# A change to a kernel

A Trainium2 kernel in raw Bass. Each change is traced through the code before it is run; then its result is given, and at the end why.

## The inputs

From the reference program:

~~~python
D_MODEL = 1024
BATCH = 1
SEQ = 256
DEPTH = 4
N_MIXERS = 3
N_GDN = (DEPTH + 2) // 3
N_SB = (DEPTH + 1) // 3
N_DSA = DEPTH // 3
D_FF = 2816
NORM_EPS = 1e-6
ROPE_THETA = 500000.0
Q_BLOCK = 128
GDN_HEADS = 8
GDN_HEAD_DIM = 128
GDN_DIM = GDN_HEADS * GDN_HEAD_DIM
GDN_CONV = 4
GDN_CHUNK = 64
GDN_IN = 4 * GDN_DIM + 2 * GDN_HEADS
SB_HEADS = 8
SB_HEAD_DIM = 128
SB_DIM = SB_HEADS * SB_HEAD_DIM
DSA_HEADS = 8
DSA_Q_RANK = 384
DSA_KV_RANK = 256
DSA_ROPE_DIM = 32
DSA_NOPE_DIM = 96
DSA_QK_DIM = DSA_ROPE_DIM + DSA_NOPE_DIM
DSA_V_DIM = 128
DSA_IDX_HEADS = 8
DSA_IDX_DIM = 64
DSA_TOPK_MAX = 256
DSA_IN = DSA_Q_RANK + DSA_KV_RANK + DSA_ROPE_DIM + DSA_IDX_DIM + DSA_IDX_HEADS
DEPTH_2 = 2
GRID_W = 64
CTX_LEN = 256
HEAD_DIM = 64
NA_HEADS = D_MODEL // 2 // HEAD_DIM
NA_WIN_ROWS = 8
NA_WIN_COLS = 16
DIFF_HEAD_DIM = 64
DIFF_V_DIM = 2 * DIFF_HEAD_DIM
DIFF_HEADS = D_MODEL // 2 // DIFF_V_DIM
NA_WIDTH = NA_HEADS * HEAD_DIM
DIFF_V_WIDTH = DIFF_HEADS * DIFF_V_DIM
def setup_inputs(seed=0):
    out = dict(first_inputs(seed))
    for name, value in second_inputs(seed + 1).items():
        if name != "x":
            out[name + "_2"] = value
    return out
def setup_inputs(seed=0):
    import zlib
    import numpy as np
    out = dict(_drawn_inputs(seed))
    spreads = {}
    factors = {'dsa_ckv_norm': 7.393, 'na_rpb_2': 5.021}
    for name, (base, spread) in spreads.items():
        noise = np.random.default_rng([zlib.crc32(name.encode()), seed]).standard_normal(out[name].shape)
        drawn = base * np.exp(spread * noise) if base else spread * noise
        out[name] = jnp.asarray(drawn.astype(out[name].dtype))
    for name, factor in factors.items():
        out[name] = (out[name] * factor).astype(out[name].dtype)
    return out
~~~

## The kernel

This version passes the check below. Parts that the changes do not touch are left out, as marked.

~~~python
from contextlib import ExitStack
import numpy as np
import concourse.bass as bass
from concourse import mybir
F32, F32R = mybir.dt.float32, mybir.dt.float32r
ALU, ACT, AX = mybir.AluOpType, mybir.ActivationFunctionType, mybir.AxisListType
P = 128
T = 256
D = 1024
KC = D // P
F = 2816
STEPS = F // 256
SLOTS = 3
PW = KC * 256
BANKS = 4
EPS = 1e-6
HEADS = 8
HD = 128
NB = 2 * T
# ... lines 20 to 22 left out
    ops = []
# ... lines 24 to 41 left out
INSIDE = dict(rows="ffn2_0", mod="ffn2_3", final_norm="b0_ctx")
# ... lines 43 to 46 left out
ROWS_IN = ("ffn1_0", "ffn2_0")
# ... lines 48 to 57 left out
UPDATES = ("ffn", "gdn", "sb", "dsa", "attn", "conv", "final")
# ... lines 59 to 73 left out
    for half in range(2):
# ... lines 75 to 99 left out
def dsa_uses():
    u = ["p0", "p1", "p2", "p3", "n1", "n2", "kr", "wt", "qi0", "qi1", "ri0", "ri1", "q0", "q1", "q2", "q3"]
    u += [f"lg{n}" for n in range(HEADS)] + [f"k{p}" for p in range(4)] + [f"v{p}" for p in range(4)] + [f"rq{p}" for p in range(4)]
    for n in range(HEADS + 2):
        u += [f"a{n}"] * (n < HEADS) + [f"t{n - 1}"] * (1 <= n <= HEADS) + [f"o{n - 2}"] * (n >= 2)
    return u
def dsa_pieces():
# ... lines 107 to 118 stand in the diff
        u += [f"t{n - 1}"] * (1 <= n <= len(UNITS)) + [f"o{n - 2}"] * (n >= 2)
        if n == SUBLN:
            u += ["dn0", "dn1"]
    return u
def attn_pieces():
    return {label: k for k, label in enumerate(CTX_PROJ + LAT_PROJ)}
MIXER_USES["attn"], PIECES_OF["attn"] = attn_uses, attn_pieces
def conv_uses():
    return ["row0", "row1"] + [f"{n}{p}" for p in range(4) for n in ("cg", "hh", "bg")]
# ... lines 128 to 165 left out
    ns = u = 0
    starts, use = [], {}
    for kind, name, prm in ops:
        starts.append(dict(ns=ns, u=u))
        for label in bank_uses(kind, prm):
# ... lines 171 to 173 left out
    return starts, use, dict(ns=ns, u=u)
class Chain:
    def __init__(self, eng, sem):
        self.eng, self.sem, self.n, self.at = eng, sem, 0, lambda c: c
    def mark(self, ins):
        ins.then_inc(self.sem, 1)
        self.n += 1
    def wait(self):
        self.eng.wait_ge(self.sem, self.at(self.n))
    def link(self, ins):
        self.mark(ins)
        self.wait()
def build(nc, wts, vec_d, const_d, x_d, c_d, bias_d, mods_d, rows_d, out, ops):
    starts, use, total = schedule(ops)
    with ExitStack() as ctx:
        def sb(name, shape, dt=F32):
            return ctx.enter_context(nc.sbuf_tensor(name, shape, dt))
        def sem(name):
            return ctx.enter_context(nc.semaphore(name))
        raw = sb("raw", [P, SLOTS, PW])
        w_hi = sb("w_hi", [P, SLOTS, PW], F32R)
        w_lo = sb("w_lo", [P, SLOTS, PW], F32R)
# ... lines 196 to 198 left out
        h_hi = sb("h_hi", [P, KC, T], F32R)
        h_lo = sb("h_lo", [P, KC, T], F32R)
# ... lines 201 to 210 left out
        acc = ctx.enter_context(nc.psum_tensor("acc", [P, BANKS, NB], F32))
# ... lines 212 to 217 left out
        def cst(name, a=0, b=None):
            at, w = CONST[name]
            return const[:, at + a:at + (w if b is None else b)]
# ... lines 221 to 231 left out
        shifted = area(10240, 16, P)
# ... lines 233 to 249 left out
        n_q, n_k, n_v = area(0, 4, T), area(1024, 4, NB), area(3072, 4, NB)
        f_q, f_k, f_v = area(5120, 4, T), area(6144, 4, NB), area(8192, 4, NB)
# ... lines 252 to 259 left out
        lo_ready = sem("lo_ready")
        w_used = sem("w_used")
        filled = sem("filled")
        taken = sem("taken")
        side_taken = sem("side_taken")
# ... lines 265 to 270 left out
        turned = sem("turned")
        n_hi_ready = sem("n_hi_ready")
        n_lo_ready = sem("n_lo_ready")
# ... lines 274 to 289 left out
        def stage(name):
            if name not in named:
                named[name] = sem(name)
            return named[name]
        def before(i, what):
            if what == "h":
                return sum(H_SPLIT[k] for k, _, _ in ops[:i])
            if what == "h_written":
                return sum(H_WRITTEN[k] for k, _, _ in ops[:i])
            if what == "norm":
                return sum(norms(k) for k, _, _ in ops[:i])
            if what == "turn":
                return sum(TURNS[k] for k, _, _ in ops[:i])
            if what == "xn":
                return 2 * sum(TURNS[k] for k, _, p in ops[:i] if not late(k, p))
            if what == "acc":
                return sum(ACC_FULL[k] for k, _, _ in ops[:i])
            if what == "ffn":
                return sum(k == "ffn" for k, _, _ in ops[:i])
            if what == "x":
                return 4 * sum(k in UPDATES and p.get("x") == "x" for k, _, p in ops[:i])
            if what == "c":
                return 4 * sum(k in UPDATES and p.get("x") == "c" for k, _, p in ops[:i])
            if what == "gdn_ops":
                return sum(k == "gdn" for k, _, _ in ops[:i])
            if what in PIECES:
                return sum(k == what for k, _, _ in ops[:i])
            raise KeyError(what)
# ... lines 318 to 332 left out
        def stat_of(i, nth=0):
            return stat[:, (before(i, "norm") + nth) % 2, :]
        def turned_bank(i, t, half, nth=0):
            return 4 * (before(i, "turn") + nth) + 2 * t + half + 1
        def tok(t):
            return slice(t * P, (t + 1) * P)
# ... lines 339 to 341 left out
        def scale_cols(prm, k):
            if "a" in prm:
                return col(prm["a"], k), None
            w = 0 if prm["x"] == "x" else 1
            j = 3 * prm["s"] * KC + k
            return der[:, prm["l"], w, j + KC:j + KC + 1], der[:, prm["l"], w, j:j + 1]
# ... lines 348 to 351 left out
        for (name, label), u in use.items():
# ... lines 353 to 389 left out
        def _(pe):
# ... lines 391 to 394 left out
            def products(o, l_h, l_l, r_h, r_l, first, last):
                nc.tensor.matmul(o, l_h, r_h, start=first, stop=False, skip_group_check=True)
                nc.tensor.matmul(o, l_h, r_l, start=False, stop=False, skip_group_check=True)
                return nc.tensor.matmul(o, l_l, r_h, start=False, stop=last, skip_group_check=True)
# ... lines 399 to 420 left out
            def turn(i, t, half, nth=0, src=None):
# ... lines 422 to 429 left out
                else:
                    pe.wait_ge(xn_ready, before(i, "xn") + 2 * nth + t + 1)
                    v = h_tok
                    if opens(i) == "ready" and not nth:
                        last = [k for k in range(i) if ops[k][0] in UPDATES and ops[k][1] not in INSIDE][-1]
# ... lines 435 to 551 left out
            def out_part(i, ns, h_at, n, t, wait=False, qs=range(4)):
                kh, half = n // 2, n % 2
                pe.wait_ge(lo_ready, ns + n + 1)
                for q in qs:
                    k, s, w = 4 * kh + q, (ns + n) % SLOTS, slice(q * NB, (q + 1) * NB)
                    if wait:
                        pe.wait_ge(h_lo_ready, h_at + k + 1)
                    m = products(acc[:, 2 * t + half, :], h_hi[:, k, tok(t)], h_lo[:, k, tok(t)], w_hi[:, s, w], w_lo[:, s, w], k == 0, k == KC - 1)
                return m
# ... lines 561 to 565 left out
            def out_second(i, ns, h_at):
                nxt = follower(i)
                out_part(i, ns, h_at, 2, 0, wait=True).then_inc(acc_full, 1)
                out_part(i, ns, h_at, 3, 0).then_inc(acc_full, 1)
                early = nxt and opens(nxt) != "norm"
                if early:
                    turn(nxt, 0, 0)
                out_part(i, ns, h_at, 2, 1).then_inc(w_used, 1)
                if early:
                    turn(nxt, 0, 1)
                out_part(i, ns, h_at, 3, 1).then_inc(w_used, 1)
                if nxt and not early:
                    turn(nxt, 0, 0)
                    turn(nxt, 0, 1)
            def out_proj(i, ns, h_at):
                out_first(i, ns, h_at)
                out_second(i, ns, h_at)
            def gdn(i, name, prm):
                ns, g = starts[i]["ns"], before(i, "gdn_ops")
                h0, a0 = before(i, "h"), 16 * before(i, "gdn_ops")
                put = lambda label: bank(use[name, label])
                mm, tr = nc.tensor.matmul, nc.tensor.transpose
                held = lambda label: pe.wait_ge(taken, use[name, label] + 1)
                nl = len(LEVELS)
                def side(f, part):
                    pe.wait_ge(lo_ready, ns + 1 + f + 1)
                    if f >= BANKS and part == 0:
                        pe.wait_ge(side_taken, a0 + f - BANKS + 1)
                    o, s = acc[:, f % BANKS, :], (ns + 1 + f) % SLOTS
                    for q in range(4 * part, 4 * part + 4):
                        for b in range(2):
                            c0 = q * 256 + b * P
                            m = products(o[:, b * T:(b + 1) * T], w_hi[:, s, c0:c0 + P], w_lo[:, s, c0:c0 + P],
                                         h_hi[:, q, :], h_lo[:, q, :], q == 0 and b == 0, q == KC - 1)
                    if part == 1:
                        m.then_inc(w_used, 1)
# ... lines 602 to 716 left out
                def with_out(at):
                    part = lambda *a, **kw: out_part(i, ns + 17, h0, *a, **kw)
# ... lines 719 to 727 left out
                    elif at == 5:
                        part(1, 1).then_inc(w_used, 1)
# ... lines 730 to 739 left out
            def sb(i, name, prm):
                ns, h0, e = starts[i]["ns"], before(i, "h"), HEADS * before(i, "sb")
                put = lambda label: bank(use[name, label])
                mm = nc.tensor.matmul
# ... lines 744 to 749 left out
                for n in range(HEADS + 2):
                    if n < HEADS:
                        o = put(f"z{n}")
                        mm(o[:, 0:T], s_k[:, n, 0:P], s_q[:, n, :], start=True, stop=True)
                        mm(o[:, T:T + P], s_k[:, n, P:T], s_q[:, n, P:T], start=True, stop=True).then_inc(filled, 1)
                    if 1 <= n <= HEADS:
# ... lines 756 to 759 left out
                        mm(o[:, P:T], cst("ones"), sp[:, T:T + P], start=False, stop=True, skip_group_check=True).then_inc(filled, 1)
# ... lines 761 to 764 left out
            def dsa(i, name, prm):
                ns, h0 = starts[i]["ns"], before(i, "h")
                put = lambda label: bank(use[name, label])
                held = lambda label: pe.wait_ge(taken, use[name, label] + 1)
                mm, tr = nc.tensor.matmul, nc.tensor.transpose
# ... lines 770 to 779 left out
                mm(put("n2")[:, 0:T], cst("half_ones"), h[:, 6, :], start=True, stop=True).then_inc(filled, 1)
# ... lines 781 to 783 left out
                mm(o[:, T:NB], cst("rope_i"), d_c[:, 6, :], start=True, stop=True).then_inc(filled, 1)
# ... lines 785 to 788 left out
                def grouped(ns, kc, k0, width, labels, h_at=None, along_=False):
                    pe.wait_ge(lo_ready, ns + 1)
                    s = ns % SLOTS
                    for gi, label in enumerate(labels):
# ... lines 793 to 805 left out
                        m.then_inc(w_used if gi == len(labels) - 1 else filled, 1)
                grouped(ns + 4, 3, 0, 512, ["qi0", "qi1"], h_at=h0)
                for p in range(2):
                    held(f"qi{p}")
                    mm(put(f"ri{p}"), cst("rope_i"), d_qi[:, 2 * p:2 * p + 2, :], start=True, stop=True).then_inc(filled, 1)
# ... lines 811 to 813 left out
                for n in range(HEADS):
# ... lines 815 to 817 left out
                    mm(o[:, P:BLK], q[:, P:T], k, start=True, stop=True).then_inc(filled, 1)
                pe.wait_ge(h_lo_ready, h0 + 5)
                grouped(ns + 7, 2, 3, D, [f"k{p}" for p in range(4)])
                grouped(ns + 8, 2, 3, D, [f"v{p}" for p in range(4)], along_=True)
                for p in range(4):
                    mm(put(f"rq{p}"), cst("rope_q"), d_q[:, 2 * p:2 * p + 2, :], start=True, stop=True).then_inc(filled, 1)
                pe.wait_ge(stage("dsa_rot"), 7)
                for n in range(HEADS + 2):
                    if n < HEADS:
                        o = put(f"a{n}")
                        mm(o[:, 0:P], d_q[:, n, 0:P], d_k[:, n, 0:P], start=True, stop=True)
                        mm(o[:, P:BLK], d_q[:, n, P:T], d_k[:, n, :], start=True, stop=True).then_inc(filled, 1)
# ... lines 830 to 839 left out
            def attn(i, name, prm):
                ns, h0 = starts[i]["ns"], before(i, "h")
                put = lambda label: bank(use[name, label])
                held = lambda label: pe.wait_ge(taken, use[name, label] + 1)
                mm, tr = nc.tensor.matmul, nc.tensor.transpose
                def project(q, label, n_at=None):
                    if label[0] == "v":
                        along(ns + q, put(label))
                    else:
                        across(ns + q, put(label), n_at=n_at)
                n0 = 4 * before(i, "turn")
                gate_rows(i, name, prm)
                turn_all(i)
                for q, label in enumerate(CTX_PROJ):
# ... lines 854 to 869 stand in the diff
                        for m, label in enumerate((f"s{n}", f"r{n}")):
                            r = slice(64 * m, 64 * m + 64)
# ... lines 872 to 882 stand in the diff
                        for b in range(4):
                            m = tr(o[:, b * P:(b + 1) * P], a_p[:, (n - 1) % 3, b * P:(b + 1) * P], cst("ident"))
                        m.then_inc(filled, 1)
                    if n >= 2:
                        held(f"t{n - 2}")
                        kind, hd, t = UNITS[n - 2]
                        o = put(f"o{n - 2}")
                        if kind == "near":
                            o, v, w = o[64 * (hd % 2):64 * (hd % 2) + 64, :], n_v, slice(64 * hd, 64 * hd + 64)
                        else:
                            v, w = f_v, slice(P * hd, P * hd + P)
                        for b in range(4):
                            m = mm(o[:, 0:P], v[:, b, w], a_pt[:, (n - 2) % 2, b * P:(b + 1) * P], start=(b == 0), stop=(b == 3))
                        m.then_inc(filled, 1)
                    if n == SUBLN:
# ... lines 898 to 904 stand in the diff
                turn_all(i)
                for p in range(4):
                    for k, n in enumerate(("cg", "hh", "bg")):
                        across(ns + 3 * p + k, bank(use[name, f"{n}{p}"]), n_at=4 * before(i, "turn") if p == k == 0 else None)
                out_proj(i, ns + 12, h0)
            pe.wait_ge(loaded, 16 * LOADS)
            for i, (kind, name, prm) in enumerate(ops):
                if name not in INSIDE:
                    dict(ffn=ffn, final=final, gdn=gdn, sb=sb, dsa=dsa, attn=attn, conv=conv)[kind](i, name, prm)
        @block.scalar
        def _(act):
            steps = Chain(act, act_steps)
            nc.scalar.preload_act_table_set("natural_log_exp_and_others")
            def fn(o, i, f, **kw):
                return nc.scalar.activation(o, i, f, **kw)
            def hi(ns):
                act.wait_ge(landed[ns % SLOTS], 16 * (ns // SLOTS + 1))
                if ns >= SLOTS:
                    act.wait_ge(w_used, ns - SLOTS + 1)
                fn(w_hi[:, ns % SLOTS, :], raw[:, ns % SLOTS, :], ACT.Copy).then_inc(hi_ready, 1)
            done = [0]
            def split_to(ns):
                while done[0] <= min(ns, total["ns"] - 1):
                    hi(done[0])
                    done[0] += 1
# ... lines 930 to 932 left out
            def statistics(i, nth=0, src=None, halves=(0, 1)):
                xs, ready, count = src or stream(i)
                st = stat_of(i, nth)
                if xs is c and not count:
                    act.wait_ge(c_loaded, 16)
                for t in halves:
                    if count:
                        act.wait_ge(ready, count - 2 + 2 * t)
# ... lines 941 to 946 stand in the diff
                for b in range(4):
                    k = 4 * half + b
                    a, shift = scale_cols(prm, k)
                    v = acc[:, 2 * t + half, b * P:(b + 1) * P]
                    if shift is None:
                        m = fn(h_hi[:, k, tok(t)], v, ACT.Copy, scale=a)
                    else:
                        steps.mark(fn(shifted[:, 8 * t + k, :], v, ACT.Identity, scale=a, bias=shift))
                if shift is not None:
                    steps.wait()
                    m = fn(h_hi[:, 4 * half:4 * half + 4, tok(t)], shifted[:, 8 * t + 4 * half:8 * t + 4 * half + 4, :], ACT.Copy)
                m.then_inc(n_hi_ready, 1)
            def turned_high_all(i, nth=0, prm=None):
                for t in range(2):
                    for half in range(2):
                        turned_high(i, t, half, nth, prm)
            def gate_rows(i, name):
                for r in range(2):
# ... lines 965 to 967 left out
                    fn(row[:, r * NB:(r + 1) * NB], wrk[:, u % BANKS, :], ACT.Copy).then_inc(taken, 1)
            def h_high(h0, w0, ks=range(KC)):
                for k in ks:
                    act.wait_ge(h_ready, w0 + k + 1)
                    fn(h_hi[:, k, :], h[:, k, :], ACT.Copy).then_inc(h_hi_ready, 1)
# ... lines 973 to 980 left out
            def ffn(i, name, prm):
# ... lines 982 to 1003 left out
                def hid_high(s):
                    wait_full(act, name, f"t{s}")
                    fn(hid_hi[:, s % 2, :, :], wrk[:, use[name, f"t{s}"] % BANKS, :].rearrange("p (a b) -> p a b", b=T), ACT.Copy).then_inc(hid_hi_ready, 1)
                jobs = mod_jobs(name) if name in MOD_OPS else []
                first = 2 if name in ROWS_IN else 1
# ... lines 1009 to 1043 left out
            def rows(i, name):
                if before(i, "h_written"):
                    act.wait_ge(h_ready, before(i, "h_written"))
                for r in range(4):
# ... lines 1048 to 1050 left out
                    fn(m_rows[:, r // 2, (r % 2) * NB:(r % 2 + 1) * NB], wrk[:, u % BANKS, :], ACT.Copy).then_inc(taken, 1)
            def final(i, name, prm):
                statistics(i)
            def gdn(i, name, prm):
# ... lines 1055 to 1063 left out
                fn(rstd[0:8, T:NB], b[0:8, 0:T], ACT.Identity, bias=col(f"gdn_dt_bias{j}")[0:8]).then_inc(taken, 1)
# ... lines 1065 to 1069 left out
                steps.wait()
                nc.scalar.preload_act_table_set("silu_and_others")
                a0 = 16 * g
                wq = lambda p, b, tap: col(f"gdn_conv{j}", tap * 24 + 2 * p + b)
                dst = (g_q, g_k, g_v)
# ... lines 1075 to 1161 left out
                def silu_gate(lv):
# ... lines 1163 to 1165 left out
                    elif lv < 3:
                        n = HALF * (lv - 1)
                        act.wait_ge(side_taken, a0 + 16)
# ... lines 1169 to 1214 left out
            def sb(i, name, prm):
                ns, h0 = starts[i]["ns"], before(i, "h")
# ... lines 1217 to 1219 left out
                for n in range(HEADS + 2):
                    if n < HEADS:
# ... lines 1222 to 1227 left out
                        fn(l, l, ACT.Ln, bias=1.0).then_inc(stage("sb_l"), 1)
# ... lines 1229 to 1232 left out
                    if n >= 2:
                        act.wait_ge(taken, use[name, f"o{n - 2}"] + 1)
                        fn(h_hi[:, n - 2, :], h[:, n - 2, :], ACT.Copy).then_inc(h_hi_ready, 1)
                split_to(ns + 16)
            def dsa(i, name, prm):
                ns, h0 = starts[i]["ns"], before(i, "h")
                bk = lambda label: wrk[:, use[name, label] % BANKS, :]
                full = lambda label: wait_full(act, name, label)
                held = lambda label: act.wait_ge(taken, use[name, label] + 1)
# ... lines 1242 to 1248 left out
                fn(rstd[:, T:NB], bk("n1")[:, T:NB], ACT.Ln, scale=1.0 / 256, bias=EPS).then_inc(taken, 1)
                held("n1")
                fn(rstd[:], rstd[:], ACT.Exp, scale=-0.5).then_inc(stage("dsa_rr"), 1)
                full("n2")
                frees(use[name, "n2"])
                fn(d_r, bk("n2")[:, 0:T], ACT.Ln, scale=1.0 / 64, bias=EPS).then_inc(taken, 1)
                held("n2")
                fn(d_r, d_r, ACT.Exp, scale=-0.5).then_inc(stage("dsa_rr"), 1)
# ... lines 1257 to 1267 left out
                for n in range(HEADS + 2):
# ... lines 1269 to 1277 left out
                    if 1 <= n <= HEADS:
# ... lines 1279 to 1282 left out
                        fn(d_pt[:, (n - 1) % 2, :], bk(f"t{n - 1}")[:, 0:BLK], ACT.Copy).then_inc(taken, 1)
                    if n >= 2:
                        held(f"o{n - 2}")
                        fn(h_hi[:, n - 2, :], h[:, n - 2, :], ACT.Copy).then_inc(h_hi_ready, 1)
                split_to(ns + 13)
            def attn(i, name, prm):
                ns, h0 = starts[i]["ns"], before(i, "h")
                bk = lambda label: wrk[:, use[name, label] % BANKS, :]
                full = lambda label: wait_full(act, name, label)
                split_to(ns + 1)
                turned_high_all(i, prm=dict(prm, x="c"))
                gate_rows(i, name)
# ... lines 1295 to 1306 stand in the diff
                        act.wait_ge(stage("at_max"), n + 1)
                        if n >= 2:
                            act.wait_ge(stage("at_p"), n - 1)
                        frees(use[name, f"s{n}"])
                        fn(a_p[:, n % 3, :], bk(f"s{n}"), ACT.Exp, bias=small[:, st:st + 1],
                           accum_out=small[:, st + 2:st + 3]).then_inc(taken, 1)
                        if n < NDIFF:
                            fn(a_p1[:, n % 2, :], bk(f"r{n}"), ACT.Exp, bias=small[:, st + 1:st + 2],
                               accum_out=small[:, st + 3:st + 4]).then_inc(taken, 1)
                    if 1 <= n <= len(UNITS):
                        full(f"t{n - 1}")
                        frees(use[name, f"t{n - 1}"])
# ... lines 1319 to 1324 stand in the diff
                    if n == SUBLN:
                        for g in range(2):
                            full(f"dn{g}")
                            frees(use[name, f"dn{g}"])
                            fn(f_rr[:, g * NB:(g + 1) * NB], bk(f"dn{g}"), ACT.Ln, scale=1.0 / P, bias=EPS).then_inc(taken, 1)
                        act.wait_ge(taken, use[name, "dn1"] + 1)
                        fn(f_rr, f_rr, ACT.Exp, scale=-0.5).then_inc(stage("at_rr"), 1)
                    if n == SUBLN + 1:
                        act.wait_ge(stage("at_d"), 1)
                        fn(h_hi[:, 0:4, :], h[:, 0:4, :], ACT.Copy).then_inc(h_hi_ready, 4)
                    if n >= NDIFF + 2 and (n - 2 - NDIFF) % 4 == 3:
                        k = 4 + (n - 2 - NDIFF) // 4
                        act.wait_ge(taken, use[name, f"o{n - 2}"] + 1)
                        fn(h_hi[:, k, :], h[:, k, :], ACT.Copy).then_inc(h_hi_ready, 1)
                split_to(ns + 24)
            def conv(i, name, prm):
                ns, h0 = starts[i]["ns"], before(i, "h")
                opening(i)
                gate_rows(i, name)
                for p in range(4):
                    for k, (n, place) in enumerate((("cg", v_cg), ("bg", v_bg))):
# ... lines 1346 to 1350 left out
                        fn(place[:, p % 2, :, :].rearrange("p a b -> p (a b)"), wrk[:, use[name, f"{n}{p}"] % BANKS, :],
                           ACT.Copy).then_inc(taken, 1)
                split_to(ns + 14)
                act.wait_ge(w_used, ns + 12)
# ... lines 1355 to 1357 left out
            fn(small[:, 0:2 * KC], col("c", 0, 2 * KC), ACT.Exp, scale=-1.0).then_inc(silu_e, 1)
# ... lines 1359 to 1364 left out
        def _(dve):
            steps = Chain(dve, dve_steps)
            tt, ts, stt = nc.vector.tensor_tensor, nc.vector.tensor_scalar, nc.vector.scalar_tensor_tensor
            def lo(ns):
                dve.wait_ge(hi_ready, ns + 1)
                tt(w_lo[:, ns % SLOTS, :], raw[:, ns % SLOTS, :], w_hi[:, ns % SLOTS, :].bitcast(F32),
                   ALU.subtract).then_inc(lo_ready, 1)
            done = [0]
            def split_to(ns):
                while done[0] <= min(ns, total["ns"] - 1):
                    lo(done[0])
                    done[0] += 1
            def h_low(h0, k):
                dve.wait_ge(h_hi_ready, h0 + k + 1)
                tt(h_lo[:, k, :], h[:, k, :], h_hi[:, k, :].bitcast(F32), ALU.subtract).then_inc(h_lo_ready, 1)
            lowered_early = set()
            def turned_low(i, t, half, nth=0, prm=None):
# ... lines 1382 to 1386 left out
                dve.wait_ge(n_hi_ready, at)
# ... lines 1388 to 1401 left out
            def normalise(i, nth=0, src=None, halves=(0, 1)):
                xs = (src or stream(i))[0]
                for t in halves:
# ... lines 1405 to 1407 left out
                    dve.wait_ge(rstd_ready, 2 * (before(i, "norm") + nth) + t + 1)
                    ts(h_tok[:, t, :], xs[:, t, :], stat_of(i, nth)[:, 2 + t:3 + t], None, ALU.mult).then_inc(xn_ready, 1)
# ... lines 1410 to 1479 left out
            def final(i, name, prm):
                xs, seen, count = stream(i)
                last = prm["a"] == "final_g"
# ... lines 1483 to 1489 left out
            def add_out(i, third, fourth):
                kind, name, prm = ops[i]
                xs, seen = stream(i)[:2]
                a0, nxt = before(i, "acc"), follower(i)
# ... lines 1494 to 1524 left out
            def gdn(i, name, prm):
# ... lines 1526 to 1544 left out
                a0 = 16 * g
                wq = lambda p, b, tap: col(f"gdn_conv{j}", tap * 24 + 2 * p + b)
                dst = (g_q, g_k, g_v)
# ... lines 1548 to 1716 left out
            def sb(i, name, prm):
                ns, h0, e = starts[i]["ns"], before(i, "h"), HEADS * before(i, "sb")
                opening(i)
                bk = lambda label: wrk[:, use[name, label] % BANKS, :]
                for p in range(8):
                    wait_full(dve, name, f"qk{p}")
                    dst = (s_q, s_k)[p // 4][:, 2 * (p % 4):2 * (p % 4) + 2, :].rearrange("p a b -> p (a b)")
# ... lines 1724 to 1771 left out
            def dsa(i, name, prm):
                ns, h0 = starts[i]["ns"], before(i, "h")
# ... lines 1774 to 1808 left out
                for p in range(4):
                    full(f"q{p}")
                    ts(two_chunks(d_q, p), bk(f"q{p}"), 128 ** -0.5, None, ALU.mult).then_inc(taken, 1)
# ... lines 1812 to 1833 left out
                for p in range(4):
                    full(f"rq{p}")
                    rotate([d_q[:, 2 * p, :], d_q[:, 2 * p + 1, :]], bk(f"rq{p}"), [cst("sin_q")] * 2, [cst("cos_q")] * 2,
                           use[name, f"rq{p}"] + 1).then_inc(stage("dsa_rot"), 1)
# ... lines 1838 to 1845 left out
                steps.wait()
                steps.link(tt(d_score, d_score, d_mask, ALU.add))
                for _ in range(TOPK // 8):
                    for t, (a, b) in enumerate(cut):
                        steps.mark(nc.vector.max(small[:, 16 + 8 * t:24 + 8 * t], d_score[:, a:b]))
                    steps.wait()
                    for t, (a, b) in enumerate(cut):
                        steps.mark(nc.vector.match_replace(d_score[:, a:b], small[:, 16 + 8 * t:24 + 8 * t], d_score[:, a:b], -3e38))
                    steps.wait()
# ... lines 1855 to 1857 left out
                steps.wait()
# ... lines 1859 to 1890 left out
            def attn(i, name, prm):
                ns, h0, l = starts[i]["ns"], before(i, "h"), prm["l"]
# ... lines 1893 to 1903 left out
                def place(q, label):
                    full(label)
                    p = int(label[-1])
                    side = 1 if "c" in label else 0
                    if label[0] == "v":
                        v = n_v if label[1] == "a" else f_v
                        dst, src = v[:, 2 * side:2 * side + 2, p * 256:(p + 1) * 256], bk(label).rearrange("p (a b) -> p a b", b=256)
                    elif label[0] == "k":
                        dst, src = (n_k if label[1] == "a" else f_k)[:, 2 * p:2 * p + 2, side * T:(side + 1) * T], half(label)
                    else:
                        dst, src = (n_q if label[1] == "a" else f_q)[:, 2 * p:2 * p + 2, :], half(label)
                    dve.wait_ge(taken, use[name, label])
                    ts(dst, src, 0.125 if label[0] == "q" else 1.0, None, ALU.mult).then_inc(taken, 1)
                    split_to(ns + q + 3)
                for q, label in enumerate(CTX_PROJ):
                    if q == 2:
                        dve.wait_ge(turned, turned_bank(i, 1, 1))
                        normalise(i, nth=1)
                    place(q, label)
# ... lines 1923 to 1944 stand in the diff
                    if n < len(UNITS):
                        for m, label in enumerate([f"s{n}"] + [f"r{n}"] * two):
                            full(label)
                            mx = nc.vector.tensor_reduce(small[:, st + m:st + m + 1], bk(label), AX.X, ALU.max, negate=True)
                            if m == 0 and two:
                                steps.mark(mx)
                        mx.then_inc(stage("at_max"), 1)
                    if n >= 2:
# ... lines 1953 to 1955 left out
                        r = slice(0, P) if kind == "diff" else slice(64 * (hd % 2), 64 * (hd % 2) + 64)
                        k = hd if kind == "diff" else 4 + hd // 2
                        nc.vector.tensor_copy(h[r, k, t * P:(t + 1) * P], bk(f"o{n - 2}")[r, 0:P]).then_inc(taken, 1)
                    if n < len(UNITS):
                        after(f"r{n}" if two else f"s{n}")
                        p_ = a_p[:, n % 3, :]
                        steps.link(nc.vector.reciprocal(small[:, st + 4:st + 5 + two], small[:, st + 2:st + 3 + two]))
                        if two:
                            steps.mark(tt(small[:, st + 6:st + 7], small[:, st + 5:st + 6], small[:, 59:60], ALU.mult))
                            steps.link(ts(p_, p_, small[:, st + 4:st + 5], None, ALU.mult))
# ... lines 1966 to 1971 stand in the diff
                        stt(v, v, small[:, 58:59], f_rr, ALU.mult, ALU.mult).then_inc(stage("at_d"), 1)
                        dve.wait_ge(h_hi_ready, h0 + 4)
                        tt(h_lo[:, 0:4, :], h[:, 0:4, :], h_hi[:, 0:4, :].bitcast(F32), ALU.subtract).then_inc(h_lo_ready, 4)
                    if n >= NDIFF + 2 and (n - 2 - NDIFF) % 4 == 3:
                        h_low(h0, 4 + (n - 2 - NDIFF) // 4)
                split_to(ns + 24)
                add_out(i, ns + 22, ns + 23)
            def conv(i, name, prm):
                ns, h0, l = starts[i]["ns"], before(i, "h"), prm["l"]
# ... lines 1981 to 1983 left out
                for p in range(4):
# ... lines 1985 to 1989 left out
                    for t, (a, b) in ((1, (0, 0)), (0, (1, 0)), (2, (0, 1))):
                        for k in range(2):
                            src, dst = u[:, k, b:T - a], v_v[:, k, a:T - b]
# ... lines 1993 to 2000 left out
                    steps.wait()
# ... lines 2002 to 2014 left out
            tt(silu_cc[:].rearrange("p a b -> p (a b)"), e, col("c", 0, 2 * KC), ALU.mult).then_inc(silu_c, 1)
# ... lines 2016 to 2021 left out
        def _(pool):
            def gdn(i, name, prm):
# ... lines 2024 to 2055 left out
            def attn(i, name, prm):
                came = [sem(f"bias_landed{q}") for q in range(4)]
                pool.wait_ge(turned, turned_bank(i, 1, 1, 1))
# ... lines 2059 to 2096 left out
def out_pieces(w):
    return w.reshape(2, 4, P, 2, NB).transpose(0, 3, 2, 1, 4).reshape(4, P, PW)
def constants():
# ... lines 2100 to 2121 left out
    two = [(64 * m + f, 64 * m + f + 8) for m in range(2) for f in range(8)]
# ... lines 2123 to 2126 left out
    two = [(64 * m + 2 * f, 64 * m + 2 * f + 1) for m in range(2) for f in range(32)]
# ... lines 2128 to 2156 left out
    return np.concatenate([v[n].reshape(P, w) for n, (_, w) in COL.items()], 1)
# ... lines 2158 to 2170 left out
def gdn_weights(prm, a):
    w, w_out = a["gdn_w_in"][prm["j"]], a["gdn_w_out"][prm["j"]]
# ... lines 2173 to 2177 left out
def dsa_weights(prm, a):
# ... lines 2179 to 2188 left out
    return [pieces(proj), flat_piece(a["dsa_w_qidx"][j]), flat_piece(uq[:, 0:512]), flat_piece(uq[:, 512:1024]),
            flat_piece(uk.reshape(256, D)), flat_piece(a["dsa_w_uv"][j]), out_pieces(a["dsa_w_out"][j])]
MIXER_WEIGHTS["dsa"] = dsa_weights
def conv_weights(prm, a):
    w = pieces(a["conv_w_in_2"][0])
    return [w[k * 4 + p:k * 4 + p + 1] for p in range(4) for k in (1, 2, 0)] + [out_pieces(a["conv_w_out_2"][0])]
# ... lines 2195 to 2201 stand in the diff
def mod_pieces(w):
    w = w.transpose(0, 2, 1).reshape(MOD_PIECES, 2, P, D)
    return np.ascontiguousarray(w.transpose(0, 2, 1, 3)).reshape(MOD_PIECES, P, 2 * D)
def rel_bias(rpb):
    t = np.arange(T)
# ... lines 2207 to 2211 left out
def kernel(**inputs):
# ... lines 2213 to 2216 left out
    arrays = dict(
# ... lines 2218 to 2222 left out
        bias=rel_bias(a["na_rpb_2"][0]),
# ... lines 2224 to 2232 left out
~~~

## The check

Each version is built for the chip and then run in the instruction-level simulator with its race detector on. The run must end, and the outputs must be finite and agree with the reference within bounds. A version can fail by a data race, a semaphore race, a deadlock, NaN or inf, wrong values, a read of memory that it has not written, or a refusal by the build. The simulator fills memory that was never written with NaN and refuses most reads of bytes that still belong to an earlier tile. The race detector takes semaphore waits and drains, with what follows from them, as order. Queue order serves between TensorE's matmuls and transposes, except in the row-tile case below; on another engine it does not order a compute instruction's write after an earlier compute instruction's read, whatever the distance. It also counts as data races, when nothing orders them, two engines on one PSUM bank and 32-partition quadrant, reads included; two matmuls from different row tiles of one tiling mode into one bank and quadrant; and two Pool instructions in which different Q7 cores both read or both write the same 16 partitions, the cores being counted from each operand's start partition. A wait on an engine's compute instruction covers its earlier compute instructions. Most reads of SBUF or PSUM bytes last written under another tensor's name are refused, padding included.

## Change 1, to the kernel above

~~~diff
--- before.py
+++ after.py
@@ -107,12 +107,16 @@
     return dict(p0=0, p1=1, p2=2, p3=3, qi1=4, q1=5, q3=6, k3=7, v3=8)
 MIXER_USES["dsa"], PIECES_OF["dsa"] = dsa_uses, dsa_pieces
 CTX_PROJ = ["kac0", "kac1", "vac0", "vac1", "kbc0", "kbc1", "vbc0", "vbc1"]
-LAT_PROJ = ["qa0", "qa1", "ka0", "ka1", "va0", "va1", "qb0", "qb1", "kb0", "kb1", "vb0", "vb1"]
+LAT_PROJ = ["qb0", "qb1", "kb0", "kb1", "vb0", "vb1"]
+SIDE_PROJ = ["qa0", "qa1", "ka0", "ka1", "va0", "va1"]
+SIDE_AT = {0: [0, 1], 1: [2, 3], 2: [4], 3: [5, 6], 4: [7], 5: [8, 9], 6: [10], 7: [11]}
+SIDE_DONE = {n: [u // 2 for u in us if u % 2] for n, us in SIDE_AT.items()}
+OUT_AT = 15
 UNITS = [("diff", n, t) for n in range(4) for t in range(2)] + [("near", n, t) for n in range(HEADS) for t in range(2)]
 NDIFF = 8
 SUBLN = NDIFF + 4
 def attn_uses():
-    u = ["row0", "row1"] + CTX_PROJ + LAT_PROJ[:10] + ["rq0", "rq1"] + LAT_PROJ[10:] + ["rk0", "rk1"]
+    u = ["row0", "row1"] + CTX_PROJ + LAT_PROJ[:4] + ["rq0", "rq1", "vb0", "rk0", "rk1", "vb1"]
     for n in range(len(UNITS) + 2):
         if n < len(UNITS):
             u += [f"s{n}"] + [f"r{n}"] * (n < NDIFF)
@@ -854,16 +858,38 @@
                     if q == 4:
                         turn_all(i, 1)
                     project(q, label, n0 if q == 0 else None)
-                for q, label in enumerate(LAT_PROJ):
+                a0 = 16 * before(i, "gdn")
+                def side(u):
+                    f, part = u // 2, u % 2
+                    pe.wait_ge(lo_ready, ns + 14 + f + 1)
+                    if f >= BANKS and part == 0:
+                        pe.wait_ge(side_taken, a0 + f - BANKS + 1)
+                    o, s = acc[:, f % BANKS, :], (ns + 14 + f) % SLOTS
+                    for q in range(4 * part, 4 * part + 4):
+                        for b in range(2):
+                            first, last, cols = q == 0 and b == 0, q == KC - 1, o[:, b * T:(b + 1) * T]
+                            if SIDE_PROJ[f][0] == "v":
+                                w = slice(q * 256, (q + 1) * 256)
+                                m = products(cols, h_hi[:, q, tok(b)], h_lo[:, q, tok(b)], w_hi[:, s, w], w_lo[:, s, w], first, last)
+                            else:
+                                w = slice(q * 256 + b * P, q * 256 + (b + 1) * P)
+                                m = products(cols, w_hi[:, s, w], w_lo[:, s, w], h_hi[:, q, :], h_lo[:, q, :], first, last)
+                    if part == 1:
+                        m.then_inc(w_used, 1)
+                def rotated(label, v):
+                    mm(put(label), cst("rope_d"), v, start=True, stop=True).then_inc(filled, 1)
+                for q, label in enumerate(LAT_PROJ[:4]):
                     project(8 + q, label, n0 + 4 if q == 0 else None)
-                    if label == "kb1":
-                        held("qb1")
-                        for p in range(2):
-                            mm(put(f"rq{p}"), cst("rope_d"), f_q[:, 2 * p:2 * p + 2, :], start=True, stop=True).then_inc(filled, 1)
+                held("qb1")
                 for p in range(2):
-                    mm(put(f"rk{p}"), cst("rope_d"), f_k[:, 2 * p:2 * p + 2, 0:T], start=True, stop=True).then_inc(filled, 1)
+                    rotated(f"rq{p}", f_q[:, 2 * p:2 * p + 2, :])
+                project(12, "vb0")
+                held("kb1")
+                for p in range(2):
+                    rotated(f"rk{p}", f_k[:, 2 * p:2 * p + 2, 0:T])
+                project(13, "vb1")
                 pe.wait_ge(stage("at_rot"), 4)
-                held("rk1")
+                held("vb1")
                 for n in range(len(UNITS) + 2):
                     if n < NDIFF:
                         _, hd, t = UNITS[n]
@@ -872,11 +898,22 @@
                             mm(put(label), f_q[r, hd, t * P:(t + 1) * P], f_k[r, hd, :], start=True, stop=True).then_inc(filled, 1)
                     elif n < len(UNITS):
                         _, hd, t = UNITS[n]
+                        if n == NDIFF:
+                            pe.wait_ge(side_taken, a0 + 4)
                         r, o = slice(64 * (hd % 2), 64 * (hd % 2) + 64), put(f"s{n}")
                         mm(o, n_q[r, hd // 2, t * P:(t + 1) * P], n_k[r, hd // 2, :], start=True, stop=False, skip_group_check=True)
                         pe.wait_ge(stage("at_bias"), hd + 1)
                         b = n_bias[:, 2 * (hd % 4) + t, :]
                         mm(o[:, 0:T], cst("ident"), b, start=False, stop=True, skip_group_check=True).then_inc(filled, 1)
+                    for u in SIDE_AT.get(n, []):
+                        side(u)
+                    if n == NDIFF + 2:
+                        pe.wait_ge(side_taken, a0 + 6)
+                    if OUT_AT <= n < OUT_AT + 8:
+                        j = n - OUT_AT
+                        m = out_part(i, ns + 20, h0, j // 4, j // 2 % 2, wait=True, qs=range(2 * (j % 2), 2 * (j % 2) + 2))
+                        if j % 4 == 3:
+                            m.then_inc(w_used, 1)
                     if 1 <= n <= len(UNITS):
                         pe.wait_ge(stage("at_p"), n)
                         o = put(f"t{n - 1}")
@@ -898,7 +935,7 @@
                         pe.wait_ge(stage("at_sq"), 1)
                         for g in range(2):
                             mm(put(f"dn{g}"), cst("ones"), f_sq[:, g * NB:(g + 1) * NB], start=True, stop=True).then_inc(filled, 1)
-                out_proj(i, ns + 20, h0)
+                out_second(i, ns + 20, h0)
             def conv(i, name, prm):
                 ns, h0 = starts[i]["ns"], before(i, "h")
                 gate_rows(i, name, prm)
@@ -941,6 +978,15 @@
                     steps.link(fn(h_tok[:, t, :], xs[:, t, :], ACT.Square, accum_out=st[:, t:t + 1]))
                     steps.link(fn(st[:, t:t + 1], st[:, t:t + 1], ACT.Ln, scale=1.0 / D, bias=EPS))
                     fn(st[:, 2 + t:3 + t], st[:, t:t + 1], ACT.Exp, scale=-0.5).then_inc(rstd_ready, 1)
+            def turned_values(i, t, half, nth):
+                act.wait_ge(turned, turned_bank(i, t, half, nth))
+                for b in range(4):
+                    k = 4 * half + b
+                    a, shift = scale_cols(ops[i][2], k)
+                    steps.mark(fn(shifted[:, 8 * t + k, :], acc[:, 2 * t + half, b * P:(b + 1) * P], ACT.Identity, scale=a, bias=shift))
+            def turned_rounded(t, half):
+                v = slice(8 * t + 4 * half, 8 * t + 4 * half + 4)
+                fn(h_hi[:, 4 * half:4 * half + 4, tok(t)], shifted[:, v, :], ACT.Copy).then_inc(n_hi_ready, 1)
             def turned_high(i, t, half, nth=0, prm=None):
                 prm = prm or ops[i][2]
                 act.wait_ge(turned, turned_bank(i, t, half, nth))
@@ -1295,12 +1341,19 @@
                 split_to(ns + 4)
                 act.wait_ge(turned, turned_bank(i, 1, 1))
                 statistics(i, nth=1)
+                split_to(ns + 6)
+                for t in range(2):
+                    for half in range(2):
+                        turned_values(i, t, half, 1)
                 split_to(ns + 10)
                 act.wait_ge(w_used, ns + 8)
-                turned_high_all(i, nth=1)
+                steps.wait()
+                for t in range(2):
+                    for half in range(2):
+                        turned_rounded(t, half)
                 act.wait_ge(stage("at_lam"), 1)
                 fn(small[:, 62:64], small[:, 60:62], ACT.Exp).then_inc(stage("at_lam_e"), 1)
-                split_to(ns + 22)
+                split_to(ns + 16)
                 for n in range(len(UNITS) + 2):
                     st = 32 + 8 * (n % 2)
                     if n < len(UNITS):
@@ -1319,6 +1372,10 @@
                         if n >= 3:
                             full(f"o{n - 3}")
                         fn(a_pt[:, (n - 1) % 2, :], bk(f"t{n - 1}"), ACT.Copy).then_inc(taken, 1)
+                    for f in SIDE_DONE.get(n, []):
+                        split_to(ns + 17 + f)
+                    if n == OUT_AT + 4:
+                        split_to(ns + 23)
                     if n == SUBLN - 1:
                         act.wait_ge(taken, use[name, f"o{NDIFF - 1}"] + 1)
                         fn(f_sq, h[:, 0:4, :].rearrange("p a b -> p (a b)"), ACT.Square).then_inc(stage("at_sq"), 1)
@@ -1923,22 +1980,33 @@
                 turned_low_all(i, 1)
                 rot = lambda v, label: rotate([v(0), v(1)], bk(label), [cst("sin_d")] * 2, [cst("cos_d")] * 2,
                                               use[name, label] + 1, a_tmp).then_inc(stage("at_rot"), 1)
-                for q, label in enumerate(LAT_PROJ):
+                for q, label in enumerate(LAT_PROJ[:4]):
                     place(8 + q, label)
-                    if label == "kb1":
-                        for p in range(2):
-                            full(f"rq{p}")
-                            rot(lambda k: f_q[:, 2 * p + k, :], f"rq{p}")
-                            dve.wait_ge(stage("at_rot"), p + 1)
+                for p in range(2):
+                    full(f"rq{p}")
+                    rot(lambda k: f_q[:, 2 * p + k, :], f"rq{p}")
+                    dve.wait_ge(stage("at_rot"), p + 1)
+                place(12, "vb0")
                 for p in range(2):
                     full(f"rk{p}")
                     rot(lambda k: f_k[:, 2 * p + k, 0:T], f"rk{p}")
                     dve.wait_ge(stage("at_rot"), p + 3)
+                place(13, "vb1")
+                a0 = 16 * before(i, "gdn")
+                def place_side(f):
+                    label, v = SIDE_PROJ[f], acc[:, f % BANKS, :]
+                    p = int(label[-1])
+                    dve.wait_ge(w_used, ns + 14 + f + 1)
+                    if label[0] == "v":
+                        dst, src = n_v[:, 0:2, p * 256:(p + 1) * 256], v.rearrange("p (a b) -> p a b", b=256)
+                    else:
+                        dst, src = (n_q if label[0] == "q" else n_k)[:, 2 * p:2 * p + 2, 0:T], v.rearrange("p (a b) -> p a b", b=T)
+                    ts(dst, src, 0.125 if label[0] == "q" else 1.0, None, ALU.mult).then_inc(side_taken, 1)
                 dve.wait_ge(stage("at_lam_e"), 1)
                 steps.link(tt(small[:, 59:60], small[:, 63:64], small[:, 62:63], ALU.subtract))
                 steps.mark(ts(small[:, 59:60], small[:, 59:60], -0.2, None, ALU.add))
                 steps.link(ts(small[:, 58:59], col("diff_subln_g"), 1.0 - 0.2, None, ALU.mult))
-                split_to(ns + 22)
+                split_to(ns + 16)
                 for n in range(len(UNITS) + 2):
                     st = 32 + 8 * (n % 2)
                     two = n < NDIFF
@@ -1966,6 +2034,11 @@
                             stt(p_, a_p1[:, n % 2, :], small[:, st + 6:st + 7], p_, ALU.mult, ALU.add).then_inc(stage("at_p"), 1)
                         else:
                             ts(p_, p_, small[:, st + 4:st + 5], None, ALU.mult).then_inc(stage("at_p"), 1)
+                    for f in SIDE_DONE.get(n, []):
+                        place_side(f)
+                        split_to(ns + 17 + f)
+                    if n == OUT_AT + 4:
+                        split_to(ns + 23)
                     if n == SUBLN + 1:
                         dve.wait_ge(stage("at_rr"), 1)
                         v = h[:, 0:4, :].rearrange("p a b -> p (a b)")
@@ -2195,7 +2268,7 @@
 def attn_weights(prm, a):
     w, w_out = pieces(a["attn_w_in_2"][0]), a["attn_w_out_2"][0]
     two = lambda j: w[2 * j:2 * j + 2]
-    return [two(j) for j in (1, 2, 4, 5, 0, 1, 2, 3, 4, 5)] + [out_pieces(np.concatenate([w_out[512:], w_out[:512]]))]
+    return [two(j) for j in (1, 2, 4, 5, 3, 4, 5, 0, 1, 2)] + [out_pieces(np.concatenate([w_out[512:], w_out[:512]]))]
 MIXER_WEIGHTS["attn"] = attn_weights
 MIXER_WEIGHTS["conv"] = conv_weights
 MIXER_WEIGHTS["sb"] = lambda prm, a: [pieces(a["sb_w_in"][prm["j"]]), out_pieces(a["sb_w_out"][prm["j"]])]
~~~

### Trace

**Step 1. Hunks in order.**
1. `LAT_PROJ` keeps the b side only. `SIDE_PROJ`, `SIDE_AT`, `SIDE_DONE` and `OUT_AT = 15` are new, and `attn_uses` has a new `wrk` order.
2. PE: `side(u)` puts six projections into `acc` banks f % 4. The b projections and rotations are reordered.
3. PE: side units run at n = 0..7, waits on `side_taken` are added at n = 8 and 10, and first-half output parts run at n = 15..22.
4. PE: `out_proj` becomes `out_second`.
5. ACT: `turned_high` is split into `turned_values` (acc to `shifted`) and `turned_rounded` (to `h_hi`).
6. ACT: the values are moved earlier, and `split_to` is spread over the loop.
7. DVE: reordered places, `place_side`, and a spread `split_to`.
8. Weight order becomes (1,2,4,5,3,4,5,0,1,2).

**Step 2. Weights and piece indices.** Pairs 3,4,5 are qb, kb, vb at pieces 8..13. Pairs 0,1,2 are qa, ka, va at 14..19. The output is 20..23, which is 24 pieces as before. `attn_pieces` enumerates `CTX_PROJ + LAT_PROJ`, giving qb0=8, kb1=11, vb0=12, vb1=13. This matches `project(12, "vb0")` and `project(13, "vb1")`. Side f uses `ns + 14 + f`, in the order qa0, qa1, ka0, ka1, va0, va1, so labels and weights agree.

**Step 3. `wrk` order.** Uses: rows 0-1, context 2-9, qb0 10, qb1 11, kb0 12, kb1 13, rq0 14, rq1 15, vb0 16, rk0 17, rk1 18, vb1 19, s0 20. PE issues in that order, and DVE takes in that order (four places, two rots, vb0, two rots, vb1). Does a rotation read an unfinished operand? `held("qb1")` precedes rq and `held("kb1")` precedes rk. `held("vb1")` is count 20, above rk1's 19, and `at_rot` 4 covers the rotated values. No gap in the counts.

**Step 4. Early `turned_values`: is `shifted` still in use?** The old contents come from the context turn and are read by ACT's rounding and, in left-out lines, by DVE's low part. ACT now waits only on `turned` of the second turn. PE issues that at q == 4, after `project(0, ..., n0)`. That projection needs all of `h_hi` and `h_lo`; the waits inside `across` are left out, but `n_at` is its argument for them. So the earlier readers precede PE's turn, and the `turned` wait carries that to ACT. `shifted` starts at 10240, where `f_v` ends (8192 + 4*512), so context places do not touch it.

`h_hi` itself is written only by `turned_rounded`, after `act.wait_ge(w_used, ns + 8)`, when all context projections have read it. `steps.wait()` stands between the marked writes of `shifted` and their reading. The shift is not None: `prm` is used with `x="c"` for the context modulation, which an "a" entry would make meaningless.

**Step 5. Can the new `split_to(ns + 6)` block ACT?** `hi(ns+6)` waits for `w_used` ns+4, meaning project 3. That needs lo(3), from DVE's place(0) with `split_to(ns+3)`. Before place(2), DVE waits in `normalise(nth=1)` on `rstd_ready`, and ACT's statistics stand before the new split. ACT then awaits the second turn, which PE issues before project 4 and which needs `xn_ready` from that normalise. DVE's place(4) wants hi(7), which comes after `turned_values`. No cycle. Pieces 8..13: `split_to(ns+16)` has hi(16) waiting w_used 14, project 13, whose lo(13) comes from place(10).

**Step 6. Loop, weight slots.** `SIDE_DONE` is {0:[0], 1:[1], 2:[], 3:[2], 4:[3], 5:[4], 6:[], 7:[5]}.
- n=0: side 0 needs lo(14), already split. ACT then does hi(17), waiting w_used 15, which is side 0 itself, issued before t.
- n=3: u=5 finishes f=2, and u=6 starts f=3 with lo(17), split at n=0.
- n=5: f=4 needs lo(18), split at n=1.
- n=6: f=5 needs lo(19), split at n=3.
- n=7: f=5 ends with w_used 20; hi(22) waits 20.
- n=18: j=3 brings w_used to 21; hi(23) at n=19 waits 21.
- n=22: j=7 brings 22, and the final hi(24) waits 22.

Every wait names PE work issued at the same n or earlier, ahead of PE's transpose wait.

**Step 7. `acc` banks.** Side f=0..5 uses banks 0,1,2,3,0,1. Side 0 writes bank 0 after projection 8, which waited for the high and low parts, so ACT's reads of `acc` are over. f=4 waits `side_taken` a0+1 and f=5 a0+2, so DVE has finished with those banks. DVE reads bank f only after w_used ns+15+f, which part 1's last matmul raises. Output at n=15 takes bank 0, later 2, 1, 3; at n=10 PE waited a0+6, so all six reads are done.

Flags: start only at q==0, b==0. The b=1 half finds cleared bits and overwrites, as the Trainium skill's PSUM page states for a second group in disjoint columns.

**Step 8. `a0 = 16 * before(i, "gdn")`.** The old code uses "gdn_ops". "gdn" resolves only if it is in `PIECES`, which is left out. "sb" resolves through the same branch, and "ffn" too has its own branch, so a separate name is no evidence of absence. The value would be the same sum. Each gdn gives 16 increments (pieces ns+1..ns+16, `a0 + 16`), which fits.

**Step 9. Is the normalised `h_hi`/`h_lo` overwritten before side reads it?** The next writer is ACT at n = SUBLN+1 = 13, after `at_d`, which needs `at_rr` and so PE's dn matmuls at n=12. Side reads end at n=7 on PE. DVE's `h` copies at n >= 2 touch `h`, not `h_hi`. Closed by the dn chain.

**Step 10. New operands before first read.** s8 at n=8 reads `n_q`, `n_k`; the wait a0+4 covers qa0..ka1. o8 at n=10 reads `n_v`; a0+6 stands earlier in that iteration. Latent destinations are `n_v[:, 0:2]`, `n_k[..., 0:T]` and `n_q`, with q scaled by 0.125, the same as `place` with side 0. For v, [128 tokens, 256] per b matches the view `(a b)`, b=256. DVE reads PSUM and writes SBUF, one tensor input; legal.

**Step 11. Output parts.** j=0..7 gives n,t = (0,0),(0,0),(0,1),(0,1),(1,0),(1,0),(1,1),(1,1), with q pairs 0-1 and 2-3. start falls on k==0 at j=0,2,4,6, each in its own bank. `h_lo_ready` h0+4 comes from DVE at n=13, before PE's n=15 needs it, and depends on nothing PE does after 12. lo(20) and lo(21) come from n=4 and n=5. `out_second` continues with k 4..7. `out_first` is left out, but its printed role is these two pieces and their two w_used increments, which j=3 and j=7 supply.

**Step 12. Weighing.** No fault appears in the printed lines. The left-out `PIECES` membership and the body of `across` remain small risks. The riskiest new access is ACT's early write of `shifted`, closed by `act.wait_ge(turned, turned_bank(i, t, half, nth))` behind PE's context projections. The reuse of `acc` by side and output is closed by `pe.wait_ge(side_taken, a0 + 6)`. The forecast is a pass.

Verdict before the run: it passes the check (chance of passing: 86 in 100).

### Result

The version passed the check. It also gave the right result on a Trainium2 chip.

## Why change 1 passed

A near version failed with a data race:

~~~text
RaceCondition: Single-core race (core 0)
READ(h_hi) without proper synchronization with prior op WRITE(h_hi) which is Activation instruction #1647, but this READ is only synchronized with Activation instructions through #1646.
Prior Instruction I-25453 : ACT Activation out=[dt.float32r@h_hi_set+1024:[[2048, 128], [256, 4], [1, 128]]] in=[dt.float32@arena_set+10752:[[15104, 128], [1, 512]], 0, 1, 0] func=ActivationFunctionType.Copy  update:S[n_hi_ready]++1
[cut]
~~~

From that version to this one:

~~~diff
--- before.py
+++ after.py
@@ -1349,6 +1349,6 @@
                 act.wait_ge(w_used, ns + 8)
                 steps.wait()
-                for half in range(2):
-                    for t in range(2):
+                for t in range(2):
+                    for half in range(2):
                         turned_rounded(t, half)
                 act.wait_ge(stage("at_lam"), 1)
~~~

The near version broke in the order in which ACT rounds the four quarters of `h_hi`. `n_hi_ready` is one running count, so a wait for a value says how many roundings are done, not which.

The near version looped `half` outside `t`, giving (t,half) = (0,0), (1,0), (0,1), (1,1). The message names the write `h_hi_set+1024` with `[256, 4], [1, 128]`, read from `arena_set+10752`. At 256 elements per k, 1024 is k = 4 and t = 0. 10752 is 10240 + 4·128, the start of `shifted` slots 4 to 7. That is (t 0, half 1): third in the near order, second here. The reader had synchronized only through #1646, one instruction short of #1647.

The reader is likely DVE's `turned_low` behind `dve.wait_ge(n_hi_ready, at)`; the message does not name it, and the definition of `at` is left out. The removed `turned_high_all(i, nth=1)` looped `t` outside, and `turned_bank` counts `2 * t + half + 1`. This version's `for t in range(2):` outside `for half in range(2):` keeps that order.

The rule, that a wait does not cover increments later than those it counts, comes from the message and the code.

The trace in hindsight. The forecast was right, but no step checked the order of the four `n_hi_ready` increments, where the near version broke. Step 4 came closest: it covered the reuse of `shifted`, the `w_used` wait and `steps.wait()`, and passed over the t/half order.

One step is false. Step 11 says `h_lo_ready` h0+4 "depends on nothing PE does after 12". DVE and ACT at n = 13 first wait for s13, t12 and o11, which PE fills at n = 13. That still precedes the use at n = 15.

Steps 4, 7, 8 and 11 leaned on left-out lines: `across`, DVE's low part, `PIECES` and `out_first`. The pass shows that `before(i, "gdn")` resolves and that the detector found no race in this run.

To carry over. When a loop that raises one counting semaphore is split or moved, check that its increments still come in the order in which the waiting engine counts them, not only that the total agrees.
